# A change to a kernel

A Trainium2 kernel in raw Bass. Each change is traced through the code before it is run; then its result is given, and at the end why.

## The inputs

From the reference program:

~~~python
D_MODEL = 2048
BATCH = 1
SEQ = 256
DEPTH = 2
N_META = 16
GRID_W = 64
EPS = 1e-6
NA_HEADS = 8
NA_DIM = 128
NA_WIDTH = NA_HEADS * NA_DIM
WIN_H = 8
WIN_W = 16
NA_QB = 16
NA_KSPAN = NA_QB + WIN_W
ML_HEADS = 4
ML_QK = 128
ML_V = 256
ML_QK_WIDTH = ML_HEADS * ML_QK
ML_WIDTH = ML_HEADS * ML_V
ML_CHUNK = 64
MIX_WIDTH = NA_WIDTH + ML_WIDTH
EVEN_SIZES = (NA_WIDTH, NA_WIDTH, NA_WIDTH, ML_QK_WIDTH, ML_QK_WIDTH, ML_WIDTH, ML_WIDTH, 4 * ML_HEADS)
EVEN_IN = 3 * NA_WIDTH + 2 * ML_QK_WIDTH + 2 * ML_WIDTH + 4 * ML_HEADS
GLA_HEADS = 4
GLA_DK = 256
GLA_DV = 512
GLA_KW = GLA_HEADS * GLA_DK
GLA_VW = GLA_HEADS * GLA_DV
GLA_RANK = 16
GLA_TAU = 16.0
GLA_CHUNK = 64
ODD_SIZES = (GLA_KW, GLA_KW, GLA_VW, GLA_VW, GLA_RANK, GLA_RANK)
ODD_IN = 2 * GLA_KW + 2 * GLA_VW + 2 * GLA_RANK
D_FF = 5632
CONV_W = 3
N_EVEN = (DEPTH + 1) // 2
N_ODD = DEPTH // 2
kernel_name = 'hybrid_natten_mlstm_gla_encoder'
_drawn_inputs = setup_inputs
def setup_inputs(seed: int = 0) -> dict:
    key = jax.random.key(seed)
    ks = jax.random.split(key, 24)
    nrm = lambda kk, shape, scale: jax.random.normal(kk, shape, jnp.float32) * scale
    gain = lambda kk, shape: 1.0 + nrm(kk, shape, 0.02)
    f_bias = jnp.linspace(3.0, 6.0, ML_HEADS, dtype=jnp.float32)
    zeros_h = jnp.zeros((ML_HEADS,), jnp.float32)
    gate_offset = jnp.concatenate([zeros_h, f_bias, zeros_h, f_bias])
    return {
        'x': nrm(ks[0], (BATCH, SEQ, D_MODEL), 1.0),
        'meta_tokens': nrm(ks[1], (N_META, D_MODEL), 1.0),
        'norm_mix': gain(ks[2], (DEPTH, D_MODEL)),
        'norm_ffn': gain(ks[3], (DEPTH, D_MODEL)),
        'ab_w_in': nrm(ks[4], (N_EVEN, D_MODEL, EVEN_IN), D_MODEL ** -0.5),
        'ab_gate_bias': nrm(ks[5], (N_EVEN, 4 * ML_HEADS), 0.01) + gate_offset,
        'ab_q_gain': gain(ks[6], (N_EVEN, NA_DIM)),
        'ab_k_gain': gain(ks[7], (N_EVEN, NA_DIM)),
        'ab_rel_bias': nrm(ks[8], (N_EVEN, NA_HEADS, 2 * WIN_H - 1, 2 * WIN_W - 1), 0.02),
        'ab_ml_gain': gain(ks[9], (N_EVEN, ML_WIDTH)),
        'ab_w_out': nrm(ks[10], (N_EVEN, MIX_WIDTH, D_MODEL), MIX_WIDTH ** -0.5),
        'c_w_in': nrm(ks[11], (N_ODD, D_MODEL, ODD_IN), D_MODEL ** -0.5),
        'c_gate_up': nrm(ks[12], (N_ODD, 2, GLA_RANK, GLA_KW), GLA_RANK ** -0.5),
        'c_gate_bias': nrm(ks[13], (N_ODD, 2, GLA_KW), 0.1),
        'c_head_gain': gain(ks[14], (N_ODD, GLA_VW)),
        'c_w_out': nrm(ks[15], (N_ODD, GLA_VW, D_MODEL), GLA_VW ** -0.5),
        'ffn_w_up': nrm(ks[16], (DEPTH, D_MODEL, 2 * D_FF), D_MODEL ** -0.5),
        'ffn_conv_w': nrm(ks[17], (DEPTH, CONV_W, 2 * D_FF), CONV_W ** -0.5),
        'ffn_conv_b': nrm(ks[18], (DEPTH, 2 * D_FF), 0.01),
        'ffn_w_down': nrm(ks[19], (DEPTH, D_FF, D_MODEL), D_FF ** -0.5),
    }
def setup_inputs(seed=0):
    import zlib
    import numpy as np
    out = dict(_drawn_inputs(seed))
    spreads = {}
    factors = {'ab_q_gain': 8.0,
     'ab_k_gain': 8.0,
     'ab_rel_bias': 49.058,
     'ab_ml_gain': 5.2,
     'c_gate_bias': 2.868,
     'c_head_gain': 19.691,
     'ffn_conv_b': 5.145,
     'norm_ffn': 4.345}
    for name, (base, spread) in spreads.items():
        noise = np.random.default_rng([zlib.crc32(name.encode()), seed]).standard_normal(out[name].shape)
        drawn = base * np.exp(spread * noise) if base else spread * noise
        out[name] = __import__('jax').numpy.asarray(drawn.astype(out[name].dtype))
    for name, factor in factors.items():
        out[name] = (out[name] * factor).astype(out[name].dtype)
    return out
~~~

## The kernel

This version passes the check below. Parts that the changes do not touch are left out, as marked.

~~~python
import numpy as np
import concourse.bass as bass
from concourse import mybir
from contextlib import ExitStack
F32 = mybir.dt.float32
F32R = mybir.dt.float32r
BF16 = mybir.dt.bfloat16
U16 = mybir.dt.uint16
ALU = mybir.AluOpType
ACT = mybir.ActivationFunctionType
AX = mybir.AxisListType
P = 128
D = 2048
KT = D // P
SEQ, META = 256, 16
T = SEQ + META
Q0 = META - 2
TILES = [(0, META), (META, P), (META + P, P)]
# ... lines 19 to 24 left out
GLA_SCALE = 256 ** -0.5
GLA_TAU = 16.0
D_FF = 5632
FT = D_FF // P
PARTS = [16, 14, 14]
RANK = 16
NEG = -1.0e30
AB_COLS, C_COLS = 48 * P, 48 * P
GATES, LRS = 16, 2 * RANK
V_MIX, V_FFN, V_ML, V_GLA, V_QG, V_KG, V_GB = 0, 32, 64, 72, 88, 89, 90
# ... lines 35 to 40 stand in the diff
    def link(self, ins):
        ins.then_inc(self.sem, 1)
        self.n += 1
        self.eng.wait_ge(self.sem, self.off + self.n)
    def mark(self, ins):
# ... lines 46 to 55 left out
def build(nc, x, meta_tokens, norm_mix, norm_ffn, ab_w_in, ab_gate_bias, ab_q_gain, ab_k_gain,
          ab_rel_bias, ab_ml_gain, ab_w_out, c_w_in, c_gate_up, c_gate_bias, c_head_gain, c_w_out,
          ffn_w_up, ffn_conv_w, ffn_conv_b, ffn_w_down, out):
    gemms = []
    state = {"it": 0, "gr": 0}
    def add(name, w, ks, iters, evac, row0=0, col0=0, x0=0, t0=0, **kw):
        ng = 8 // len(ks)
        gemms.append(dict(name=name, w=w, row0=row0, ks=ks, ng=ng, gs=len(ks), iters=iters, col0=col0, evac=evac,
                          x0=x0, t0=t0, it0=state["it"], gr0=state["gr"], **kw))
# ... lines 65 to 67 left out
    add("ml_in", ab_w_in[0], full, 6, "store", col0=24 * P, p0=24, ready=0)
    add("na_in", ab_w_in[0], full, 6, "store", p0=0, ready=0)
    add("ml_out", ab_w_out[0], half, 2, "resid", row0=8, ready=16)
    add("na_out", ab_w_out[0], half, 2, "resid", x0=8, ready=24)
    def ffn(layer, ready, up_t0, down_t0):
        f0 = 0
        for part, nt in enumerate(PARTS):
            add(f"up{layer}{part}", ffn_w_up[layer], full, nt // 2, "conv", col0=f0 * P, t0=up_t0,
                layer=layer, f0=f0, ready=ready)
# ... lines 77 to 87 left out
    G = {g["name"]: g for g in gemms}
# ... lines 89 to 93 left out
    for g, before in zip(gemms[1:], gemms):
# ... lines 95 to 99 left out
    with ctx:
        place = {"at": 16512}
        def sb(name, shape, dt=F32, at=None):
# ... lines 103 to 109 left out
        act_hi = sb("act_hi", [P, KT, T], F32R)
        act_lo = sb("act_lo", [P, KT, T], F32R)
        raw = sb("raw", [P, 4, 4 * 256])
        w_hi = sb("w_hi", [P, 4, 4 * 256], F32R)
        w_lo = sb("w_lo", [P, 4, 4 * 256], F32R)
        ident = sb("ident", [P, P])
        ones = sb("ones", [P, P])
        vec = sb("vec", [P, V_N])
        conv = sb("conv", [P, 2, 4, 2 * FT])
        tail_w = sb("tail_w", [P, KT, GATES + LRS])
        tail = sb("tail", [LRS, T])
        gate_b = sb("gate_b", [GATES, 1])
        eps = sb("eps", [P, 2])
        ntmp = sb("ntmp", [P, 4, T])
        rstd = sb("rstd", [P, T])
# ... lines 125 to 128 left out
        M = zone + 48 * TB + 3 * D * 4
# ... lines 130 to 160 left out
        gup = sb("gup", [LRS, 2, 8 * P], at=zone + 32 * TB)
# ... lines 162 to 173 left out
        sq = sb("sq", [P, KT, T], at=zone + 48 * TB)
        tok = sb("tok", [P, 3, D], at=zone)
        stage = sb("stage", [P, 9, P], at=M)
        ostage = sb("ostage", [P, 2, D], at=zone + 48 * TB)
        ps = ctx.enter_context(nc.psum_tensor("ps", [P, 8, 512], F32))
        pm = [ps[:, 4 + b, :] for b in range(4)]
        names = {}
        def S(name):
            if name not in names:
# ... lines 183 to 190 stand in the diff
            nm_scores nm_max nm_exp nm_norm nm_ptdone nm_ptcopied
            ml_sel ml_c ml_cbk ml_ln ml_nm ml_en ml_cols ml_colc ml_cb ml_scores ml_x_done ml_w_done ml_pn ml_used
            ml_ptdone ml_ptcopied ml_pv ml_stored ml_made po_sq po_ss po_rt po_gate
            gu_mm gu_x gu_ln b_done gl_dsub gl_psub gl_exp gl_dmul gl_pmul gl_g gl_cp gl_pv gl_stored
            lmask_done out_done out_evac out_sent sel_done""".split()
        for n in all_sems:
            S(n)
        def bcast(ap, n, at=1):
            dims = [list(v) for v in ap.ap]
            dims.insert(at, [0, n])
            return bass.AP(ap.tensor, ap.offset, dims)
        def strided(ap, dims):
            return bass.AP(ap.tensor, ap.offset, [list(ap.ap[0])] + dims)
# ... lines 204 to 250 left out
        NORM_BEFORE = [None, "na_out", "down02", "gl_out1"]
# ... lines 252 to 274 left out
        def _(sp):
            def fetch(g, i, s, wait=True):
                n = g["w"].shape[1]
                grp, c = s // g["gs"], s % g["gs"]
                kc = g["ks"][c]
                if wait:
                    sp.wait_ge(S("split_done"), (i + g["it0"]) * 8 + (s - 3))
# ... lines 282 to 284 left out
                else:
                    off, step = g["col0"] + grp * 256, g["ng"] * 256
                src = bass.AP(g["w"].tensor, g["w"].offset + row * n + off + i * step,
                              [[n, P], [n * P, kc], [1, 256]])
                dst = raw[:, s % 4, 0:kc * 256].rearrange("p (k c) -> p k c", k=kc)
# ... lines 290 to 296 stand in the diff
            for s in range(4, 8):
                fetch(gemms[0], 0, s)
            for g in gemms:
                with sp.Fori(1 if g["it0"] == 0 else 0, g["iters"]) as i:
                    for s in range(8):
                        fetch(g, i, s)
            for n in range(8):
                q, b = n // 2, n % 2
                sp.wait_ge(S("out_evac"), n + 1)
                sp.dma_start(out[0, b * P:(b + 1) * P, 512 * q:512 * (q + 1)],
                             ostage[:, b, 512 * q:512 * (q + 1)]).then_inc(S("out_sent"), 16)
            sp.wait_ge(S("out_sent"), 16 * 8)
        @block.gpsimd
        def _(pool):
            chain = Chain(pool, S("pool_chain"))
            g_ = nc.gpsimd
            chain.link(g_.memset(ident[:, :], 0.0))
            g_.affine_select(out=ident[:, :], in_=ident[:, :], compare_op=ALU.not_equal, fill=1.0, base=0,
                             pattern=[[-1, P]], channel_multiplier=1).then_inc(S("const_done"), 1)
# ... lines 316 to 322 left out
            pool.wait_ge(S("act_ready"), KT)
# ... lines 324 to 377 left out
                e, k_ = level_mul(v, "k")
                g_.tensor_tensor(e, e, k_, ALU.mult).then_inc(S("gl_pmul"), 1)
            norm(3)
        @block.scalar
# ... lines 382 to 403 stand in the diff
                act.wait_ge(landed[s % 4], n * 32 + 16 * (s // 4 + 1))
                act.wait_ge(S("used"), n * 8 + (s - 3))
                A(w_hi[:, s % 4, 0:kc * 256], raw[:, s % 4, 0:kc * 256], ACT.Copy).then_inc(S("hi_done"), 1)
            def evac(g, i, grp):
                if g["evac"] != "conv":
                    return
                c = i + g["c0"]
                o0 = META if g["t0"] else 0
                if grp == 0 and not (isinstance(c, int) and c == 0):
                    act.wait_ge(S("mid_done"), c * 2)
                act.wait_ge(S("u_ready"), c * 2 + (grp + 1))
                for m in range(2):
                    mt = i * 2 + (grp * FT + g["f0"] + m)
                    ins = A(acc[:, grp, m, o0:T], un[:, grp, m, o0:T], ACT.Identity,
                            bias=conv[:, g["layer"], 3, bass.ds(mt, 1)], scale=conv[:, g["layer"], 1, bass.ds(mt, 1)])
                ins.then_inc(S("conv_mid"), 1)
                if grp == 1:
                    act.wait_ge(S("gates_done"), c + 1)
                    A(sg[:, :, o0:T], acc[:, 0, :, o0:T], ACT.Silu).then_inc(S("silu_done"), 1)
            def gemm(g, first=None, beside=None, last_beside=None):
                def body(i, nxt, ni, side=None, late=False):
                    for s in range(8):
# ... lines 426 to 429 left out
                        elif nxt:
# ... lines 431 to 434 left out
                        elif s % g["gs"] == g["gs"] - 1:
# ... lines 436 to 443 left out
                        body(i, g, i + 1, beside)
                else:
                    with act.Fori(start, last) as i:
                        body(i, g, i + 1)
# ... lines 448 to 457 stand in the diff
                    norm_high(n, k)
                    norm_high(n, k + 1)
                    yield
            def norm(n):
                g = G[NORM_BEFORE[n]]
                act.wait_ge(S("used"), 8 * (g["it0"] + g["iters"]))
                for k in range(NORM_EARLY[n], KT):
# ... lines 465 to 472 stand in the diff
                yield
                if n == 0:
                    yield
                    act.wait_ge(S("par_done"), 2)
                    flat = conv[:, :, :, :].rearrange("p a b c -> p (a b c)")
                    A(flat[:, 0:440], pm[2][:, 0:440], ACT.Copy)
                    A(flat[:, 440:704], pm[3][:, 0:264], ACT.Copy).then_inc(S("par_evac"), 1)
                    yield
            def vt_copy(n, b):
                act.wait_ge(S("vt_done"), n + 1)
                c = VT_COL[n]
                A(v_tok[0:META, 0, c:c + P], pm[b][0:META, 2 * P:3 * P], ACT.Copy)
                A(v_tok[:, 1:3, c:c + P], strided(pm[b], [[P, 2], [1, P]]), ACT.Copy).then_inc(S("vt_copied"), 1)
            def load_bias(n):
# ... lines 487 to 489 left out
                for rr in range(2):
                    r = 2 * qt + 1 - rr
                    dst = bias[64 * rr:64 * rr + 64, n % 4, META:T].rearrange("p (r c) -> p r c", r=ROWS)
                    off = ab_rel_bias.offset + hd * 15 * 31 + (WIN_H - 1 - r) * 31 + (WIN_W - 1) - (GRID_W - 1)
                    act.dma_start(dst, bass.AP(ab_rel_bias.tensor, off, [[1, GRID_W], [31, ROWS], [1, GRID_W]])).then_inc(S(f"bias_in{n % 4}"), 16)
            qk = proj[:, 0:16, :].rearrange("p (g h) t -> p g h t", h=NA_HEADS)
            def even():
                M_ = ML_HEADS
                for t in range(EVEN_TICKS):
                    for n, b in EVEN_VT.get(t - 1, ()):
                        vt_copy(n, b)
                    if t == 1:
                        act.wait_ge(S("ml_sel"), 1)
                        for j in range(4):
                            ins = A((row_f if j % 2 else row_c)[:, j // 2, :], pm[j][0:M_, 0:T], ACT.Copy)
# ... lines 505 to 511 left out
                    if t == 5:
                        act.wait_ge(S("ml_cols"), 1)
                        A(cols[:, 1:3, :, :, :].rearrange("p a b c d -> p (a b c d)"), pm[0][:, 16:48], ACT.Copy)
                        A(cols[0:META, 0, :, :, :].rearrange("p b c d -> p (b c d)"), pm[0][0:META, 0:16],
                          ACT.Copy).then_inc(S("ml_colc"), 1)
# ... lines 517 to 523 left out
                    if u is not None:
                        t0, tn = TILES[u % 3]
# ... lines 526 to 529 left out
                        A(ml_ptt[:, :, t0:t0 + tn], strided(pm[3], [[P, 2], [1, tn]]), ACT.Copy).then_inc(S("ml_ptcopied"), 1)
                    hd = at_tick(t, MIX0 + 9, PER_HEAD, M_)
                    if hd is not None:
                        act.wait_ge(S("ml_pv"), hd + 1)
                        A(y_ml[:, 2 * hd:2 * hd + 2, :], ps[:, 4:6, 0:T], ACT.Copy).then_inc(S("ml_stored"), 1)
# ... lines 535 to 538 left out
                        act.wait_ge(S("bank_free"), 2 + G["na_in"]["gr0"])
# ... lines 540 to 542 left out
                    if hd is not None:
# ... lines 544 to 546 left out
                        A(e_rr[:, :], pm[0][:, 0:T], ACT.Sqrt, bias=eps[:, 0:1], scale=1.0 / 256).then_inc(S("po_rt"), 1)
                    u = at_tick(t, MIX0, UNIT, 3 * M_)
                    if u is not None:
                        tn = TILES[u % 3][1]
                        act.wait_ge(S("ml_x_done"), u + 1)
                        A(ml_x[0:tn, :, :], ml_x[0:tn, :, :], ACT.Exp).then_inc(S("ml_w_done"), 1)
                    k = at_tick(t, QK0 + 2, 2, NA_HEADS)
                    if k is not None:
# ... lines 555 to 557 left out
                        A(rt2[:, :, :], ps[:, 6:8, 0:T], ACT.Sqrt, bias=eps[:, 0:1], scale=1.0 / P).then_inc(S("qk_rt"), 1)
                    k = at_tick(t, QK0, 2, NA_HEADS)
                    if k is not None:
                        act.wait_ge(S("ml_used"), 3 * M_)
                        act.wait_ge(S("bank_free"), 2 + G["na_in"]["gr0"] + 4 + k // 2 + 1)
# ... lines 563 to 571 left out
                    if t == META0 + 2:
                        act.wait_ge(S("nm_ptdone"), 1)
                        A(na_mt[:, :, :], pm[3][0:META, P:2 * P], ACT.Copy).then_inc(S("nm_ptcopied"), 1)
                        act.wait_ge(S("nm_ptcopied"), 1)
                    n = at_tick(t, NA0 + 3, 1, NA_UNITS)
                    if n is not None:
                        hd, qt = n // 2, n % 2
                        t0 = TILES[1 + qt][0]
# ... lines 580 to 582 left out
                        if qt == 0:
                            A(pt_m[:, hd % 2, 0:META], na_mt[:, hd, :], ACT.Copy)
                        A(pt_m[:, hd % 2, t0:t0 + P], pm[2][0:META, 2 * P:3 * P][:, ::-1], ACT.Copy)
                        A(pt[:, hd % 2, :, t0:t0 + P], strided(pm[2][:, P - 1:P], [[P, 2], [-1, P]]),
                          ACT.Copy).then_inc(S("na_ptcopied"), 1)
                    hd = at_tick(t, NA0 + 5, 2, NA_HEADS)
                    if hd is not None:
# ... lines 590 to 592 left out
                        A(ntmp[:, hd % 4, :], pm[3][:, 0:T], ACT.Copy).then_inc(S("na_stored"), 1)
                        act.wait_ge(S("na_stored"), hd + 1)
                        A(act_hi[:, 8 + hd, :], ntmp[:, hd % 4, :], ACT.Copy).then_inc(S("x_hi"), 1)
# ... lines 596 to 602 left out
                        if n + 4 < NA_UNITS:
                            load_bias(n + 4)
                    for k in Y_SPLIT.get(t, ()):
                        act.wait_ge(S("used"), 8 * (G["ml_out"]["it0"] - 1) + 5 + k // 4)
                        act.wait_ge(S("ml_made"), k + 1)
# ... lines 608 to 631 stand in the diff
            gemm(G["ml_out"], beside=mixers)
            finish(mixers)
            gemm(G["na_out"], last_beside=norm_early(1))
            def ffn_stage(layer, n):
                norm(n)
                gemm(G[f"up{layer}0"], first=norm_side(n))
                gemm(G[f"down{layer}0"])
                gemm(G[f"up{layer}1"])
                gemm(G[f"down{layer}1"])
                gemm(G[f"up{layer}2"])
# ... lines 642 to 644 left out
            def gates_side():
                yield from norm_side(2)
                yield
                act.wait_ge(S("gup_in"), 1)
                for j in range(2):
                    act.dma_start(gup[RANK * j:RANK * (j + 1), j, :], c_gate_up[0, j]).then_inc(S("gup_in"), 16)
                yield
            def decays():
                for q in range(8):
                    j, k = q // 4, 2 * (q % 4)
                    yield
# ... lines 656 to 658 left out
                    for m in range(2):
                        n = 8 * j + k + m
                        ins = A(bc[:, j, k + m, :], pm[2 * (q % 2) + m][:, 0:T], ACT.Identity, bias=vec[:, V_GB + n:V_GB + n + 1])
# ... lines 662 to 664 left out
                    yield
# ... lines 666 to 668 left out
            def gla():
                for t in range(GL_TICKS):
                    for n in GL_VT.get(t - 1, ()):
                        vt_copy(16 + n, 2 + n % 2)
                    if t - 1 in WEIGH:
                        n = WEIGH[t - 1]
                        act.wait_ge(S("gl_pv"), n + 1)
                        A(o_tile(n)[:, Q0:T], pm[2 + n % 2][:, Q0:T], ACT.Copy).then_inc(S("gl_stored"), 1)
                    if t in SILU:
                        hd = SILU[t]
                        act.wait_ge(S("bank_free"), 2 + G["v_in"]["gr0"] + 8 + 2 * (hd + 1))
# ... lines 680 to 688 left out
                    if t - 1 in SQUARE:
                        hd = SQUARE[t - 1]
                        act.wait_ge(S("po_ss"), 4 + hd + 1)
                        A(bc[:, 0, 2 * hd, Q0:T], pm[2 + hd % 2][:, Q0:T], ACT.Sqrt, bias=eps[:, 1:2],
                          scale=1.0 / (512 * GLA_SCALE ** 2)).then_inc(S("po_rt"), 1)
                    for v in ((0, 1) if t == 0 else (t + 1,)):
                        if v < len(level_units):
# ... lines 696 to 699 left out
                            A(e, e, ACT.Exp, scale=1.0 / GLA_TAU).then_inc(S("gl_exp"), 1)
# ... lines 701 to 703 left out
            def high(k):
                act.wait_ge(S("n_ready"), k + 1)
                act.wait_ge(S("used"), 8 * (G["gl_out0"]["it0"] - 1) + 5 + k // 4)
                A(act_hi[:, k, Q0:T], o_tile(k)[:, Q0:T], ACT.Copy).then_inc(S("x_hi"), 1)
# ... lines 708 to 718 left out
            def ending():
                for t in range(8 * 4 + 6):
                    for b in range(2):
                        q = at_tick(t, 8 + 2 + 2 * b, 8, 4)
                        if q is not None:
                            n = 2 * q + b
                            act.wait_ge(S("out_done"), n + 1)
                            A(ostage[:, b, 512 * q:512 * (q + 1)], pm[n % 4][:, :], ACT.Copy).then_inc(S("out_evac"), 1)
# ... lines 727 to 731 left out
        def _(dve):
# ... lines 733 to 735 left out
            V.memset(ones[:, :], 1.0).then_inc(S("const_done"), 1)
            V.memset(eps[:, 0:1], EPS)
            V.memset(eps[:, 1:2], EPS / GLA_SCALE ** 2).then_inc(S("const_done"), 1)
            dve.sem_inc(S("bank_free"), 2)
            def lo(g, it, s):
                kc = g["ks"][s % g["gs"]]
                dve.wait_ge(S("hi_done"), (it + g["it0"]) * 8 + (s + 1))
                V.tensor_tensor(w_lo[:, s % 4, 0:kc * 256], raw[:, s % 4, 0:kc * 256],
                                w_hi[:, s % 4, 0:kc * 256].bitcast(F32), ALU.subtract).then_inc(S("split_done"), 1)
            def evac(g, i, grp):
# ... lines 746 to 749 left out
                dve.wait_ge(S("used"), n * 8 + g["gs"] * (grp + 1))
                if g["evac"] == "resid":
                    hh = h[:, bass.ds(i * (2 * g["ng"]) + 2 * grp, 2), t0:T]
                    V.tensor_tensor(hh, banks, hh, ALU.add).then_inc(S("bank_free"), 1)
                    return
                rs = bcast(rstd[:, t0:T], 2)
                if g["evac"] == "v":
# ... lines 757 to 759 left out
                    V.tensor_tensor(ntmp[:, 2 * (gi % 2):2 * (gi % 2) + 2, :], banks, rs, ALU.mult).then_inc(S("bank_free"), 1)
                    return
                if g["evac"] == "store":
                    o = proj[:, bass.ds(i * 4 + (g["p0"] + 2 * grp), 2), t0:T]
                    V.tensor_tensor(o, banks, rs, ALU.mult).then_inc(S("bank_free"), 1)
# ... lines 765 to 768 left out
                V.tensor_tensor(un[:, grp, :, t0:T], banks, rs, ALU.mult).then_inc(S("u_ready"), 1)
                dve.wait_ge(S("u_ready"), c * 2 + (grp + 1))
                dve.sem_inc(S("bank_free"), 1)
                dve.wait_ge(S("conv_mid"), c * 2 + (grp + 1))
# ... lines 773 to 783 left out
                if grp == 0:
                    ins.then_inc(S("gates_done"), 1)
                    dve.wait_ge(S("gates_done"), c + 1)
                    return
                link(ins)
                dve.wait_ge(S("silu_done"), c + 1)
                for m in range(2):
                    V.tensor_tensor(gp[:, m, o0:T], sg[:, m, o0:T], acc[:, 1, m, o0:T], ALU.mult).then_inc(S("mid_done"), 1)
                high = []
                for m in range(2):
                    dve.wait_ge(S("mid_done"), c * 2 + (m + 1))
# ... lines 795 to 799 left out
                ins.then_inc(S("mid_split"), 1)
                dve.wait_ge(S("mid_split"), c + 1)
            def gemm(g, first=None, beside=None, last_beside=None):
                per = 7 if g["evac"] == "conv" else 0
                def body(i, nxt, ni, side=None, late=False):
                    for s in range(8):
# ... lines 806 to 814 left out
                        elif s % g["gs"] == g["gs"] - 1:
# ... lines 816 to 832 left out
            def norm_low(n, k):
                v0, base = NORM_V[n], NORM_READY[n]
                dve.wait_ge(S("x_hi"), base + k + 1)
                V.scalar_tensor_tensor(act_lo[:, k, :], h[:, k, :], vec[:, v0 + k:v0 + k + 1], act_hi[:, k, :].bitcast(F32),
                                       ALU.mult, ALU.subtract).then_inc(S("act_ready"), 1)
            def norm_early(n):
                for k in range(0, NORM_EARLY[n], 2):
                    norm_low(n, k)
                    norm_low(n, k + 1)
                    yield
            def norm(n):
                for k in range(NORM_EARLY[n], KT):
# ... lines 845 to 853 stand in the diff
                dve.wait_ge(S("rt_ready"), n + 1)
                V.reciprocal(rstd[:, :], rstd[:, :]).then_inc(S("rs_ready"), 1)
                dve.wait_ge(S("rs_ready"), n + 1)
                yield
                if n in (0, 2):
                    w = GATES if n == 0 else LRS
                    dve.wait_ge(S("tail_done"), n // 2 + 1)
                    ins = V.tensor_tensor(tail[0:w, :], pm[1][0:w, 0:T], rstd[0:w, :], ALU.mult)
                    if n == 0:
                        link(ins)
                        ins = V.tensor_scalar(tail[0:w, :], tail[0:w, :], gate_b[:, :], None, ALU.add)
                    ins.then_inc(S("tail_evac"), 1)
                    yield
            def turn(ap, d):
                return ap[:, d, ::-1] if d else ap[:, d, :]
            def mix_x(u):
                hd, tt = u // 3, u % 3
                t0, tn = TILES[tt]
# ... lines 872 to 874 left out
                for d in range(2):
                    mk = strip[0:tn, d, META + P - t0:META + P - t0 + T]
                    ins = V.scalar_tensor_tensor(ml_x[0:tn, d, :], cb(hd, d)[0:tn], cols[0:tn, tt, d, 0, hd:hd + 1],
                                                 mk, ALU.add, ALU.min)
                ins.then_inc(S("ml_x_done"), 1)
            def mix_p(u):
                hd, tt = u // 3, u % 3
                tn = TILES[tt][1]
# ... lines 883 to 936 left out
            def low(hd):
                dve.wait_ge(S("x_hi"), 24 + hd + 1)
                V.tensor_tensor(act_lo[:, 8 + hd, :], ntmp[:, hd % 4, :], act_hi[:, 8 + hd, :].bitcast(F32),
                                ALU.subtract).then_inc(S("act_ready"), 1)
            def even():
                one = bass.AP(ones, 0, [[P, ML_HEADS], [0, T]])
                for t in range(EVEN_TICKS):
# ... lines 944 to 985 left out
                    for k in Y_SPLIT.get(t, ()):
                        dve.wait_ge(S("x_hi"), KT + k + 1)
# ... lines 988 to 1007 left out
            def gates_side():
                dve.wait_ge(S("act_ready"), NORM_READY[2] + KT)
                V.memset(proj[:, 0:8, 0:Q0], 0.0)
                V.memset(gup[:, :, :], 0.0).then_inc(S("gup_in"), 1)
                yield from norm_side(2)
            def gla():
# ... lines 1014 to 1026 left out
                def take(u):
# ... lines 1028 to 1048 left out
                    elif H == META:
# ... lines 1050 to 1056 left out
                for t in range(GL_TICKS):
# ... lines 1058 to 1069 left out
                    yield
            def make(k):
# ... lines 1072 to 1075 left out
                    dve.wait_ge(S("po_gate"), 4 + hd + 1)
                    link(V.reciprocal(rr, rr))
                link(V.scalar_tensor_tensor(o, o, vec[:, V_GLA + k:V_GLA + k + 1], rr, ALU.mult, ALU.mult))
                V.tensor_tensor(o, o, proj[:, 32 + k, Q0:T], ALU.mult).then_inc(S("n_ready"), 1)
            def low_gla(k):
# ... lines 1081 to 1088 stand in the diff
            mixers = even()
            gemm(G["ml_in"], first=norm_side(0), last_beside=mixers)
            gemm(G["na_in"], beside=mixers)
            gemm(G["ml_out"], beside=mixers)
            finish(mixers)
            gemm(G["na_out"], last_beside=norm_early(1))
            def ffn_stage(layer, n):
                norm(n)
                gemm(G[f"up{layer}0"], first=norm_side(n))
                gemm(G[f"down{layer}0"])
                gemm(G[f"up{layer}1"])
                gemm(G[f"down{layer}1"])
                gemm(G[f"up{layer}2"])
# ... lines 1102 to 1117 left out
        def _(pe):
            mm = nc.tensor.matmul
            tr = nc.tensor.transpose
            def gemm(g, first=None, beside=None, last_beside=None):
# ... lines 1122 to 1124 left out
                def body(i, side=None):
                    n = i + g["it0"]
                    for s in range(8):
                        grp, c = s // g["gs"], s % g["gs"]
                        kc, k0 = g["ks"][c], sum(g["ks"][:c])
                        if c == 0:
                            pe.wait_ge(S("bank_free"), i * g["ng"] + (g["gr0"] + grp + 1))
                        if grp == 0:
                            if mid:
                                pe.wait_ge(S("mid_split"), g["c0"] + (k0 + kc + 1) // 2)
                            else:
                                pe.wait_ge(S("act_ready"), g["ready"] + k0 + kc)
                        pe.wait_ge(S("split_done"), n * 8 + (s + 1))
                        for m in range(2):
                            o = ps[:, 2 * (grp % 2) + m, 0:T - t0]
                            for k in range(kc):
                                kk = g["x0"] + k0 + k
                                w0 = k * 256 + m * P
                                wh, wl = w_hi[:, s % 4, w0:w0 + P], w_lo[:, s % 4, w0:w0 + P]
# ... lines 1144 to 1147 left out
                        ins.then_inc(S("used"), 1)
# ... lines 1149 to 1156 left out
                if beside:
                    for i in range(start, last):
                        body(i, beside)
                else:
# ... lines 1161 to 1169 stand in the diff
                ins.then_inc(S("ss_ready"), 1)
                yield
                if n in (0, 2):
                    o, w = (0, GATES) if n == 0 else (GATES, LRS)
                    pe.wait_ge(S("tail_scaled"), n // 2 + 1)
                    for k in range(KT):
                        ins = mm(pm[1][0:w, 0:T], tail_w[:, k, o:o + w], h[:, k, :], start=(k == 0), stop=(k == KT - 1))
                    ins.then_inc(S("tail_done"), 1)
                    yield
                if n == 0:
                    pe.wait_ge(S("conv_in"), 16 * 8)
                    for j in range(8):
                        b = pm[2] if j < 5 else pm[3]
                        ins = tr(b[:, 88 * (j % 5):88 * (j % 5 + 1)], stage[0:88, j, :], ident[0:88, 0:88])
                    ins.then_inc(S("par_done"), 1)
                    yield
            def vt(n, src, b):
                tr(pm[b][0:META, 2 * P:3 * P], src[:, 0:META], ident[:, :])
                tr(pm[b][:, 0:P], src[:, META:META + P], ident[:, :])
                tr(pm[b][:, P:2 * P], src[:, META + P:T], ident[:, :]).then_inc(S("vt_done"), 1)
# ... lines 1190 to 1193 left out
            def even():
                gr = G["na_in"]["gr0"]
                for t in range(EVEN_TICKS):
                    if t == 0:
                        pe.wait_ge(S("tail_evac"), 1)
                        for j in range(4):
                            ins = mm(pm[j][0:ML_HEADS, 0:T], ident[0:GATES, 4 * j:4 * j + 4], tail[0:GATES, :], start=True, stop=True)
# ... lines 1201 to 1222 left out
                    if u is not None:
                        hd, (t0, tn) = u // 3, TILES[u % 3]
                        if u == 0:
                            pe.wait_ge(S("bank_free"), 2 + gr)
# ... lines 1227 to 1229 left out
                        mm(pm[2][0:tn, 0:T], proj[:, 24 + hd, t0:t0 + tn], proj[:, 28 + hd, :], start=True, stop=True).then_inc(S("ml_scores"), 1)
# ... lines 1231 to 1241 left out
                    if u is not None:
                        tn = TILES[u % 3][1]
# ... lines 1244 to 1249 left out
                        tr(b[:, P:P + tn], ml_sum[0:tn, META + P:T], ident[0:tn, 0:tn]).then_inc(S("ml_ptdone"), 1)
# ... lines 1251 to 1266 left out
                    for n, b in EVEN_VT.get(t, ()):
                        if n < 8:
                            pe.wait_ge(S("bank_free"), 2 + 8)
                        else:
                            pe.wait_ge(S("bank_free"), 2 + gr + 8 + (n - 8) // 2 + 1)
# ... lines 1272 to 1302 left out
                    if n is not None:
# ... lines 1304 to 1309 left out
                        tr(b[:, P:2 * P], na_p[:, n % 2, META + P:T], ident[:, :]).then_inc(S("na_ptdone"), 1)
# ... lines 1311 to 1320 left out
            def decays():
                pe.wait_ge(S("tail_evac"), 2)
                pe.wait_ge(S("gup_in"), 33)
# ... lines 1324 to 1337 left out
            def gla():
                pe.wait_ge(S("bank_free"), 2 + G["v_in"]["gr0"])
                pe.wait_ge(S("gu_x"), 8)
                for t in range(GL_TICKS):
# ... lines 1342 to 1347 left out
                    for n in GL_VT.get(t, ()):
                        pe.wait_ge(S("bank_free"), 2 + G["v_in"]["gr0"] + n // 2 + 1)
# ... lines 1350 to 1357 left out
                    yield
            def squares(hd):
                pe.wait_ge(S("po_sq"), 4 + hd + 1)
                for j in range(4):
                    ins = mm(pm[2 + hd % 2][:, Q0:T], ones[:, :], bc[:, j // 2, 2 * hd + j % 2, Q0:T], start=(j == 0), stop=(j == 3))
                ins.then_inc(S("po_ss"), 1)
            def unit(u):
# ... lines 1365 to 1382 left out
                elif H == META:
                    gram(b[0:META, 0:P], 0, META, META, P, L, R)
                    ins = gram(b[:, P:P + META], META, P, 0, META, L, R)
                else:
                    gram(b[0:META, 0:P], 0, META, META + P, P, L, R)
                    gram(b[:, P:2 * P], META, P, META + P, P, L, R)
# ... lines 1389 to 1405 stand in the diff
            gemm(G["ml_out"], beside=mixers)
            finish(mixers)
            gemm(G["na_out"])
            def ffn_stage(layer, n):
                gemm(G[f"up{layer}0"], first=norm_side(n))
                gemm(G[f"down{layer}0"])
                gemm(G[f"up{layer}1"])
                gemm(G[f"down{layer}1"])
                gemm(G[f"up{layer}2"])
# ... lines 1415 to 1427 left out
            def ending():
                for t in range(8 * 4 + 6):
                    for b in range(2):
                        q = at_tick(t, 8 + 1 + 2 * b, 8, 4)
                        if q is not None:
                            n, t0 = 2 * q + b, TILES[1 + b][0]
                            pe.wait_ge(S("bank_free"), 2 + G["down12"]["gr0"] + 2 * (q + 1))
                            if n >= 4:
                                pe.wait_ge(S("out_evac"), n - 3)
                            for j in range(4):
                                ins = tr(pm[n % 4][:, j * P:(j + 1) * P], h[:, 4 * q + j, t0:t0 + P], ident[:, :])
# ... lines 1439 to 1461 left out
~~~

## The check

Each version is built for the chip and then run in the instruction-level simulator with its race detector on. The run must end, and the outputs must be finite and agree with the reference within bounds. A version can fail by a data race, a semaphore race, a deadlock, NaN or inf, wrong values, a read of memory that it has not written, or a refusal by the build. The simulator fills memory that was never written with NaN and refuses most reads of bytes that still belong to an earlier tile.

## Change 1, to the kernel above

~~~diff
--- before.py
+++ after.py
@@ -35,6 +35,7 @@
 V_N = 106
 LEVELS = [("in", H) for H in (1, 2, 4, 8, 16, 32, 64)] + [("edge", META), ("edge", META + P)]
 NL = len(LEVELS)
+PAR0 = 288
 class Chain:
     def __init__(self, eng, sem):
         self.eng, self.sem, self.n, self.off = eng, sem, 0, 0
@@ -183,8 +184,8 @@
                 names[name] = ctx.enter_context(nc.semaphore(name))
             return names[name]
         landed = [S(f"weights_landed{j}") for j in range(4)]
-        all_sems = """const_done param_in conv_in tail_in gup_in hi_done split_done used bank_free u_ready conv_mid gates_done
-            silu_done mid_done mid_split act_chain dve_chain pool_chain xT_done h_built par_done par_evac
+        all_sems = """const_done param_in conv_in tail_in c_tail_in meta_in gup_in hi_done split_done used bank_free u_ready conv_mid gates_done
+            silu_done mid_done mid_split act_chain dve_chain pool_chain xT_done h_dve h_act par_done par_evac
             sq_ready sq_added ss_ready rt_ready rs_ready x_hi act_ready n_ready tail_scaled tail_done tail_evac
             vt_done vt_copied qk_sq qk_ss qk_rt qk_ready bias_ready
             na_scores na_biased na_max na_exp na_norm na_ptdone na_ptcopied na_pv na_stored mask_done
@@ -290,7 +291,6 @@
                 sp.dma_start(dst, src).then_inc(landed[s % 4], 16)
             for q in range(4):
                 c0 = q * 512
-                sp.dma_start(tok[0:META, 0, c0:c0 + 512], meta_tokens[:, c0:c0 + 512]).then_inc(S(f"tok_in{q}"), 16)
                 sp.dma_start(tok[:, 1:3, c0:c0 + 512],
                              bass.AP(x.tensor, x.offset + c0, [[D, P], [P * D, 2], [1, 512]])).then_inc(S(f"tok_in{q}"), 16)
                 fetch(gemms[0], 0, q, wait=False)
@@ -382,22 +382,29 @@
         def _(act):
             chain = Chain(act, S("act_chain"))
             A = nc.scalar.activation
+            act.dma_start(tok[0:META, 0, :], meta_tokens[:, :]).then_inc(S("meta_in"), 16)
             rows_of = [(norm_mix, 32), (norm_ffn, 32), (ab_ml_gain, 8), (c_head_gain, 16),
                        (ab_q_gain, 1), (ab_k_gain, 1), (c_gate_bias, 16)]
             at = 0
             for v, n in rows_of:
                 act.dma_start(stage[at:at + n, 8, :], bass.AP(v.tensor, v.offset, [[P, n], [1, P]])).then_inc(S("param_in"), 16)
                 at += n
-            def load_more():
-                act.dma_start(gate_b[:, :], ab_gate_bias.rearrange("a g -> g a")).then_inc(S("tail_in"), 16)
-                for w, c0, n, o in ((ab_w_in[0], AB_COLS, GATES, 0), (c_w_in[0], C_COLS, LRS, GATES)):
-                    act.dma_start(tail_w[:, :, o:o + n], bass.AP(w.tensor, w.offset + c0,
-                                  [[w.shape[1], P], [w.shape[1] * P, KT], [1, n]])).then_inc(S("tail_in"), 16)
-                for layer in range(2):
-                    for tap in range(4):
-                        v = ffn_conv_w[layer, tap] if tap < 3 else ffn_conv_b[layer]
-                        act.dma_start(stage[0:2 * FT, 4 * layer + tap, :],
-                                      v.rearrange("(m p) -> m p", p=P)).then_inc(S("conv_in"), 16)
+            def load_tail(w, c0, n, o, arrived):
+                act.dma_start(tail_w[:, :, o:o + n], bass.AP(w.tensor, w.offset + c0,
+                              [[w.shape[1], P], [w.shape[1] * P, KT], [1, n]])).then_inc(S(arrived), 16)
+            def load_conv(m):
+                layer, tap = m // 4, m % 4
+                v = ffn_conv_w[layer, tap] if tap < 3 else ffn_conv_b[layer]
+                act.dma_start(stage[0:2 * FT, m, :], v.rearrange("(m p) -> m p", p=P)).then_inc(S("conv_in"), 16)
+            def load_more(q):
+                if q == 0:
+                    act.dma_start(gate_b[:, :], ab_gate_bias.rearrange("a g -> g a")).then_inc(S("tail_in"), 16)
+                    load_tail(ab_w_in[0], AB_COLS, GATES, 0, "tail_in")
+                elif q < 4:
+                    for m in range(3 * q - 3, min(3 * q, 8)):
+                        load_conv(m)
+                else:
+                    load_tail(c_w_in[0], C_COLS, LRS, GATES, "c_tail_in")
             def hi(g, it, s):
                 n = it + g["it0"]
                 kc = g["ks"][s % g["gs"]]
@@ -448,10 +455,7 @@
                 body(last, g["next"], 0, beside or last_beside)
             def norm_high(n, k):
                 v0 = NORM_V[n]
-                if n == 0:
-                    act.wait_ge(S("h_built"), k // 2 + 1)
-                else:
-                    act.wait_ge(S("bank_free"), 2 + G[NORM_BEFORE[n]]["gr0"] + k // 2 + 1)
+                act.wait_ge(S("bank_free"), 2 + G[NORM_BEFORE[n]]["gr0"] + k // 2 + 1)
                 A(act_hi[:, k, :], h[:, k, :], ACT.Copy, scale=vec[:, v0 + k:v0 + k + 1]).then_inc(S("x_hi"), 1)
             def norm_early(n):
                 for k in range(0, NORM_EARLY[n], 2):
@@ -465,8 +469,15 @@
                     norm_high(n, k)
             def norm_side(n):
                 for q in range(4):
+                    if n == 0:
+                        act.wait_ge(S("h_dve"), q + 1)
+                        act.wait_ge(S("h_act"), q + 1)
                     A(sq[:, 4 * q:4 * q + 4, :], h[:, 4 * q:4 * q + 4, :], ACT.Square).then_inc(S("sq_ready"), 1)
-                    yield
+                    if n == 0:
+                        load_more(q)
+                    yield
+                if n == 0:
+                    load_more(4)
                 yield
                 act.wait_ge(S("ss_ready"), n + 1)
                 A(rstd[:, :], pm[0][:, 0:T], ACT.Sqrt, bias=eps[:, 0:1], scale=1.0 / D).then_inc(S("rt_ready"), 1)
@@ -608,24 +619,19 @@
                         A(act_hi[:, k, :], y_ml[:, k, :], ACT.Copy).then_inc(S("x_hi"), 1)
                     yield
             act.wait_ge(S("const_done"), 3)
-            for k in range(0, KT, 2):
-                act.wait_ge(S("xT_done"), k + 2)
-                A(h[:, k:k + 2, :], ps[:, k % 4:k % 4 + 2, 0:T], ACT.Copy).then_inc(S("h_built"), 1)
-                if k == 2:
-                    act.wait_ge(S("par_done"), 1)
-                    A(vec[:, :], pm[0][:, 0:V_N], ACT.Copy).then_inc(S("par_evac"), 1)
-                    act.wait_ge(S("par_evac"), 1)
-                    norm_high(0, 0)
-                    norm_high(0, 1)
-                if k:
-                    norm_high(0, k)
-                    norm_high(0, k + 1)
-                if k % 4 == 2 and k < 12:
-                    s = k // 4
-                    act.wait_ge(landed[s], 16)
-                    A(w_hi[:, s, :], raw[:, s, :], ACT.Copy).then_inc(S("hi_done"), 1)
-                if k == 2:
-                    load_more()
+            A(rstd[:, 0:1], ones[:, 0:1], ACT.Copy)
+            act.wait_ge(S("par_done"), 1)
+            A(vec[:, :], pm[0][:, PAR0:PAR0 + V_N], ACT.Copy).then_inc(S("par_evac"), 1)
+            act.wait_ge(S("par_evac"), 1)
+            for k in range(KT):
+                act.wait_ge(S("xT_done"), k + 1)
+                A(act_hi[:, k, :], pm[k % 4][:, 0:T], ACT.Copy, scale=vec[:, V_MIX + k:V_MIX + k + 1]).then_inc(S("x_hi"), 1)
+                if k % 4 == 3:
+                    A(h[:, k - 1:k + 1, :], ps[:, 6:8, 0:T], ACT.Copy).then_inc(S("h_act"), 1)
+                    if k < 12:
+                        s = k // 4
+                        act.wait_ge(landed[s], 16)
+                        A(w_hi[:, s, :], raw[:, s, :], ACT.Copy).then_inc(S("hi_done"), 1)
             mixers = even()
             gemm(G["ml_in"], first=norm_side(0), last_beside=mixers)
             gemm(G["na_in"], beside=mixers)
@@ -845,9 +851,12 @@
                     norm_low(n, k)
             def norm_side(n):
                 for t in range(5):
-                    if t == 1 and n in (0, 2):
+                    if t == (4 if n == 0 else 1) and n in (0, 2):
                         o, w = (0, GATES) if n == 0 else (GATES, LRS)
-                        dve.wait_ge(S("tail_in"), 48)
+                        if n == 0:
+                            dve.wait_ge(S("tail_in"), 32)
+                        else:
+                            dve.wait_ge(S("c_tail_in"), 16)
                         V.tensor_tensor(tail_w[:, :, o:o + w], tail_w[:, :, o:o + w],
                                         bcast(vec[:, NORM_V[n]:NORM_V[n] + KT], w, 2), ALU.mult).then_inc(S("tail_scaled"), 1)
                     yield
@@ -1081,8 +1090,15 @@
                 dve.wait_ge(S("x_hi"), 64 + k + 1)
                 V.tensor_tensor(act_lo[:, k, Q0:T], o_tile(k)[:, Q0:T], act_hi[:, k, Q0:T].bitcast(F32),
                                 ALU.subtract).then_inc(S("act_ready"), 1)
-            dve.wait_ge(S("par_evac"), 1)
             for k in range(KT):
+                if k % 4 == 0:
+                    dve.wait_ge(S("xT_done"), k + 2)
+                    V.tensor_copy(h[:, k:k + 2, :], ps[:, 4:6, 0:T]).then_inc(S("h_dve"), 1)
+                    dve.wait_ge(S("h_dve"), k // 4 + 1)
+                if k == 0:
+                    dve.wait_ge(S("par_evac"), 1)
+                if k % 4 == 2:
+                    dve.wait_ge(S("h_act"), k // 4 + 1)
                 norm_low(0, k)
                 if k % 4 == 3 and k < 12:
                     lo(gemms[0], 0, k // 4)
@@ -1161,9 +1177,26 @@
                     with pe.Fori(start, last) as i:
                         body(i)
                 body(last, beside or last_beside)
+            def turn_in(k):
+                pe.wait_ge(S(f"tok_in{k // 4}"), 16)
+                if k == 0:
+                    pe.wait_ge(S("meta_in"), 16)
+                if k >= 4:
+                    pe.wait_ge(S("x_hi"), k - 3)
+                    pe.wait_ge(S("h_dve" if k % 4 < 2 else "h_act"), k // 4)
+                for tt, (t0, tn) in enumerate(TILES):
+                    ins = tr(pm[k % 4][:, t0:t0 + tn], tok[0:tn, tt, k * P:(k + 1) * P], ident[0:tn, 0:tn])
+                ins.then_inc(S("xT_done"), 1)
             def norm_side(n):
                 for t in range(4):
-                    yield
+                    if n == 0 and t < 2:
+                        for k in range(8 + 4 * t, 12 + 4 * t):
+                            turn_in(k)
+                    yield
+                if n == 0:
+                    pe.wait_ge(S("x_hi"), KT)
+                    pe.wait_ge(S("h_dve"), 4)
+                    pe.wait_ge(S("h_act"), 4)
                 pe.wait_ge(S("sq_added"), 3 * n + 3)
                 for k in range(4):
                     ins = mm(pm[0][:, 0:T], ones[:, :], sq[:, k, :], start=(k == 0), stop=(k == 3))
@@ -1389,17 +1422,11 @@
                     ins = gram(b[:, 2 * P:3 * P + META], META + P, P, 0, META + P, L, R)
                 ins.then_inc(S("gl_g"), 1)
             pe.wait_ge(S("const_done"), 3)
-            for k in range(KT):
-                pe.wait_ge(S(f"tok_in{k // 4}"), 32)
-                if k >= 4:
-                    pe.wait_ge(S("h_built"), k // 2 - 1)
-                for tt, (t0, tn) in enumerate(TILES):
-                    ins = tr(ps[:, k % 4, t0:t0 + tn], tok[0:tn, tt, k * P:(k + 1) * P], ident[0:tn, 0:tn])
-                ins.then_inc(S("xT_done"), 1)
-                if k == 3:
+            for k in range(8):
+                if k == 2:
                     pe.wait_ge(S("param_in"), 16 * 7)
-                    tr(pm[0][:, 0:V_N], stage[0:V_N, 8, :], ident[0:V_N, 0:V_N]).then_inc(S("par_done"), 1)
-            pe.wait_ge(S("h_built"), KT // 2)
+                    tr(pm[0][:, PAR0:PAR0 + V_N], stage[0:V_N, 8, :], ident[0:V_N, 0:V_N]).then_inc(S("par_done"), 1)
+                turn_in(k)
             mixers = even()
             gemm(G["ml_in"], first=norm_side(0), last_beside=mixers)
             gemm(G["na_in"], beside=mixers)
~~~

### Trace

1. Hunks in order.
 - `PAR0 = 288` is a column offset.
 - Semaphores: `c_tail_in`, `meta_in`, `h_dve`, `h_act` enter and `h_built` leaves.
 - SP no longer loads the meta rows of `tok`, so each `tok_in{q}` reaches 16. ACT now loads them (`meta_in`).
 - `load_more(q)` is split, and the odd tail moves to `c_tail_in`.
 - `norm_high` loses its n == 0 branch.
 - ACT `norm_side(0)` waits on `h_dve`/`h_act` and issues the loads.
 - The ACT prologue makes `act_hi` straight from PSUM, and copies `h` from banks 6, 7.
 - DVE scales the tail at t == 4, and copies `h` from banks 4, 5.
 - PE gains `turn_in` on banks 4..7. Tiles 8..15 move into `norm_side(0)`, and the parameter transpose goes to `pm[0]` columns 288..393.

2. Token loads. `turn_in(0)` waits `tok_in0 >= 16` and `meta_in >= 16`. The meta DMA fills all 2048 columns once, so later k on the same PE queue are covered. Each `tok_in{q}` has one remaining DMA. All transposed bytes are written first.

3. Bank reuse by `turn_in`. For k=4 (bank 4) it waits `x_hi >= 1` and `h_dve >= 1`. These are the ACT read of tile 0 and the DVE copy of tiles 0, 1. For k=6 (bank 6) it waits `x_hi >= 3`, `h_act >= 1`. For k=15 it waits `x_hi >= 12`, `h_act >= 3`; ACT's third `h_act` comes at k=11. Every earlier reader of the bank is named. The parameter read by ACT precedes `x_hi` 1 with a wait on `par_evac`, so `turn_in(4)` follows that too.

4. Can the split prologue deadlock? PE does tiles 0..7, then the gemm. The first block needs `act_ready >= 4` and `split_done >= 1`. ACT makes `hi_done` 1 at k=3, and DVE makes the low parts and `lo` at k=3. The generator must then advance for tiles 8..15. The stepping lines are left out, but seven yields in `norm_side(0)` and eight blocks per body fit one step per block. Then tiles 8..11 come by the end of block 0 and 12..15 by the end of block 1. Block 2 needs `act_ready >= 12` and block 3 needs 16. Both are then reachable, because ACT and DVE depend only on `xT_done` and each other's earlier counts.

5. Production of `h`. DVE at k=0 waits `xT_done >= 2`, copies tiles 0 and 1 and waits its own `h_dve >= 1`. At k=2 it waits `h_act >= 1`, which ACT posts after `xT_done >= 4`. At k=14 it waits `h_act >= 4`. `norm_low` therefore reads written `h`. The squares wait for both counts at q+1. PE's tail matmul follows waits of 4 on both. No stale `h` is found.

6. Values. The old `act_hi` was `h * vec` rounded to F32R, and the new one takes the same product from the PSUM copy of the same number. DVE then subtracts it from `h * vec`. `vec` is copied and waited for by ACT before use, and DVE waits `par_evac >= 1`. `x_hi` still ends this phase at 16, so the later bases stand.

7. Tail and convolution loads. `tail_in` receives 16 for `gate_b` and 16 for the even tail, matching the wait of 32. `c_tail_in` receives 16, matching n == 2. Convolution indices are 0..2, 3..5, 6..7: eight DMAs, matching `16 * 8`. The odd-tail DMA can run beside the even scaling, but it writes columns 16..47 and the scaling touches 0..15. Stage slice 8, holding parameters, is outside the convolution slices.

8. Memory and small operands. `tok` takes 24576 bytes at `zone`, while `sq` starts 48*1088 = 52224 bytes further on, so early squares do not cover tokens still to be transposed. The dummy `A(rstd[:, 0:1], ones[:, 0:1], ACT.Copy)` follows `const_done >= 3`, and ACT rewrites `rstd` before its use. The parameter columns end at 394 of 512.

9. Does the new parameter location keep its bank private? PE runs `turn_in(0)` into bank 4, `turn_in(1)` into bank 5, and at k=2 waits only `param_in >= 112` before `tr(pm[0][:, PAR0:PAR0 + V_N], ...)`. That is a write to bank 4, all 128 partitions. DVE meanwhile needs only `xT_done >= 2` for `V.tensor_copy(h[:, k:k + 2, :], ps[:, 4:6, 0:T])`, a read of banks 4 and 5 on all partitions. The first `h_dve` is not awaited by PE until `turn_in(4)`. So after `xT_done` = 2, the write and the read have no order in either direction. The bytes differ (288..393 against 0..271), but the bank and quadrants are the same. The Trainium skill's PSUM page states that a TensorE write and a VectorE access in one bank and quadrant collide even at disjoint columns. No semaphore separates this pair.

10. Is the same unordered pairing present between readers? ACT reads `pm[0][:, 288:394]` after `par_done`, and then `pm[0][:, 0:T]` at `xT_done >= 1`. DVE may still be copying banks 4 and 5. At k=4 ACT waits `xT_done >= 5` and DVE `xT_done >= 6`, and again nothing orders their reads of banks 4 and 5. The same page counts read against read as a collision. ACT alone reads 6 and 7. Before the change, the `h` transposes used banks 0..3, the parameter transpose had bank 4 to itself, and ACT alone read both, so this exposure is new.

11. The remaining `pm` uses in `norm_side(0)`. Before `mm(pm[0]...)` PE waits `x_hi >= 16`, `h_dve >= 4`, `h_act >= 4`, so the sum of squares, the tail in bank 5 and the convolution transposes in 6 and 7 follow every prologue reader.

12. Weighing. Counts, data dependences and values close on the printed lines. The standing fault is bank 4: PE's parameter write is unordered with DVE's first `h` copy, followed by unordered ACT and DVE reads of banks 4 and 5. It is met right after the second tile. The expected failure is a PSUM bank conflict. The doubt is whether the detector judges by bank or by bytes, since the bytes of PE's write and DVE's read are disjoint.

Verdict before the run: it fails with a data race (chance of passing: 44 in 100).

### Result

The version failed with a data race.

~~~text
PsumBankConflict: PSUM bank conflict (core 0): PE WRITE(ps) and the earlier DVE READ(ps) both use PSUM bank 4, partitions 0-31, and nothing orders them: the earlier instruction is DVE instruction #4 and engine PE is only synchronized with DVE instructions through #3.
Prior Instruction I-5494 : DVE TensorCopy wait:S[xT_done]>=2 out=[dt.float32@h_49_set:[[4352, 128], [1, 544]]] in=[dt.float32@ps_set+2048:[[4096, 128], [512, 2], [1, 272]]]  update:S[h_dve]++1
Current Instruction I-9406 :  PE Matmult wait:S[param_in]>=112 out=[dt.float32@ps_set+2336:[[4096, 128], [1, 106]]] in=[dt.float32@ident_55_set:[[128, 106], [1, 106]], dt.float32@stage_111_set+1024:[[1152, 106], [1, 128]]] start_tensor_calc=True stop_tensor_calc=True is_transpose=True tile_size=(128, 128) tile_position=(0, 0)  update:S[par_done]++1
~~~

## Trying a fix

Step 9 found this: DVE instruction #4 is the first `h` copy, waiting `xT_done` >= 2, and `I-9406` is the parameter write in bank 4. DVE must wait for `x_hi`, which follows `par_done`; that also orders step 10's reads of banks 4 and 5.

~~~diff
--- before.py
+++ after.py
@@ -1093,5 +1093,5 @@
             for k in range(KT):
                 if k % 4 == 0:
-                    dve.wait_ge(S("xT_done"), k + 2)
+                    dve.wait_ge(S("x_hi"), k + 2)
                     V.tensor_copy(h[:, k:k + 2, :], ps[:, 4:6, 0:T]).then_inc(S("h_dve"), 1)
                     dve.wait_ge(S("h_dve"), k // 4 + 1)
~~~

`x_hi` >= k + 2 puts each DVE copy after ACT's reads of banks 4 and 5, hence after both transposes and the parameter write. PE's wait on `h_dve` keeps the next tiles behind that copy. No cycle appears: `x_hi` k + 2 needs only earlier `h_dve` counts. Only ACT raises `x_hi` on the printed lines, so its counts stay ordered. The remaining risk is a second fault in left-out stepping or Pool lines, judged modest. Chance of passing: 83 in 100.

The patched version passed the check.

The run confirms that the pair in bank 4 is ordered; the patched version was not run on a chip. The patch cures the fault, giving up the `h` copy beside ACT's reads of that tile pair and the parameters.

"DVE must wait for `x_hi`" is too strong: PE could wait for `h_dve` before the parameter transpose, which would order the first tile pair and leave step 10's reads from k=4 on unordered. "needs only earlier `h_dve` counts" omits `par_done`, `xT_done`, `h_act` and `landed`.

## Why change 1 failed

The Trainium skill's PSUM page gives the rule: a TensorE write and a VectorE access to one bank and quadrant collide even at disjoint columns, giving error 1004 and mostly wrong reads. A chip would be harmed whenever the two overlap in time (not run). Before the change, the parameter transpose shared its bank with no `h` transpose, and ACT was the one reader of both.

The trace in hindsight. Step 9 decided it, and its "The first `h_dve` is not awaited by PE until `turn_in(4)`" holds. So does step 10's "Before the change, the `h` transposes used banks 0..3, the parameter transpose had bank 4 to itself, and ACT alone read both".

Step 4's "ACT and DVE depend only on `xT_done` and each other's earlier counts" is too narrow: ACT also waits on `par_done` and on `landed[s]`, which SP's first fetches raise without waiting on `split_done`. Its conclusion is not affected: the patched version ran to the end. Step 4 rested on left-out stepping lines.

Step 12's doubt, bank or bytes, is settled: by bank. Step 10's ACT and DVE read pairs are a second fault by the same page, which the failing run did not report. The patched version orders them as well, so no run tested them alone.

To carry over. When a transpose is moved into unused columns of a PSUM bank, check by bank and quadrant that its write and its evacuation are ordered against every other engine's access there. A second engine added as a reader of that bank needs the same check.
